# A change to a kernel

A Trainium2 kernel in Tile. Each change is traced through the code before it is run; then its result is given, and at the end why.

## The inputs

From the reference program:

~~~python
D_MODEL = 1024
BATCH = 1
SEQ = 1024
DEPTH = 1
CTX_LEN = 256
GRID_W = 64
SSD_D_INNER = 2 * D_MODEL
SSD_HEADDIM = 64
SSD_HEADS = SSD_D_INNER // SSD_HEADDIM
SSD_GROUPS = 8
SSD_HPG = SSD_HEADS // SSD_GROUPS
SSD_STATE = 128
SSD_CHUNK = 128
CONV_K = 4
CONV_LEFT = 2
LRU_WIDTH = D_MODEL
LRU_BLOCKS = 8
LRU_BLOCK_W = LRU_WIDTH // LRU_BLOCKS
LRU_C = 8.0
MLP_HIDDEN = 4 * D_MODEL
N_BRANCH = 2
N_MOD = 6
DEEPNORM_ALPHA = (2 * DEPTH) ** 0.25
DEEPNORM_BETA = (8 * DEPTH) ** -0.25
LN_EPS = 1e-6
RMS_EPS = 1e-5
SSD_BC_W = SSD_GROUPS * SSD_STATE
SSD_XB = SSD_D_INNER + SSD_BC_W
SSD_XBC = SSD_D_INNER + 2 * SSD_BC_W
SSD_DT = 2 * SSD_HEADS
O_DT = SSD_XB
O_LRU = O_DT + SSD_DT
STATE_COLS = O_LRU + LRU_WIDTH
O_C = STATE_COLS
O_Z = O_C + SSD_BC_W
O_LRU_GATE = O_Z + SSD_D_INNER
O_MERGE = O_LRU_GATE + LRU_WIDTH
IN_COLS = O_MERGE + N_BRANCH * D_MODEL
kernel_name = 'hybrid_ssd_rglru_dit_block'
_first_inputs = setup_inputs
_narrow_inputs = setup_inputs
~~~

The reference program's inputs, by name, type and shape:

~~~text
x: float32 [1, 1024, 1024]
c: float32 [1, 1024]
ctx: float32 [1, 256, 1024]
c_ctx: float32 [1024]
w_mod: float32 [1, 1024, 6144]
b_mod: float32 [1, 6144]
w_in: float32 [1, 1024, 10304]
b_gate: float32 [1, 2048]
ssd_conv_w: float32 [1, 4, 4096]
ssd_conv_b: float32 [1, 4096]
ssd_dt_bias: float32 [1, 2, 32]
ssd_a_log: float32 [1, 2, 32]
ssd_d: float32 [1, 32]
ssd_norm_w: float32 [1, 2048]
lru_conv_w: float32 [1, 4, 1024]
lru_conv_b: float32 [1, 1024]
lru_wa: float32 [1, 2, 8, 128, 128]
lru_ba: float32 [1, 2, 1024]
lru_wi: float32 [1, 2, 8, 128, 128]
lru_bi: float32 [1, 2, 1024]
lru_lambda: float32 [1, 2, 1024]
w_br_ssd: float32 [1, 2048, 1024]
w_br_lru: float32 [1, 1024, 1024]
w_out: float32 [1, 1024, 1024]
ln1_g: float32 [1, 1024]
ln1_b: float32 [1, 1024]
w_mlp1: float32 [1, 1024, 4096]
b_mlp1: float32 [1, 4096]
w_mlp2: float32 [1, 4096, 1024]
b_mlp2: float32 [1, 1024]
ln2_g: float32 [1, 1024]
ln2_b: float32 [1, 1024]
~~~

## The kernel

This version passes the check below. Parts that the changes do not touch are left out, as marked.

~~~python
import math
from contextlib import ExitStack
import concourse.bass as bass
import concourse.tile as tile
from concourse import mybir
from concourse._compat import with_exitstack
from concourse.masks import make_identity
F32 = mybir.dt.float32
F32R = mybir.dt.float32r
AF = mybir.ActivationFunctionType
OP = mybir.AluOpType
PSUM = bass.MemoryType.PSUM
DRAM = bass.MemoryType.DRAM
D = 1024
S = 1024
CT = 256
TT = S + CT
KT = D // 128
ALPHA = 2.0 ** 0.25
LN_EPS = 1e-6
RMS_EPS = 1e-5
BIG = 1e30
GK = math.sqrt(2.0 / math.pi)
BACC = dict(dynamic_dma_scratch_size=1024)
T_X, T_B, T_LRU, T_C, T_Z, T_G, T_M = 0, 16, 24, 32, 40, 56, 64
VEC = {}
# ... lines 27 to 32 left out
NVEC = _n
ROWS = {"bm2": 0, "bm5": 1, "ln1g": 2, "ln1b": 3, "ln2g": 4, "ln2b": 5, "bmlp2": 6}
def _log1p_poly(deg=11):
    import numpy as np
    n = 400
    x = 0.5 + 0.5 * np.cos(np.pi * (np.arange(n) + 0.5) / n)
    ch = np.polynomial.chebyshev.Chebyshev.fit(x, np.log1p(x) / x, deg, domain=[0, 1])
    return [float(v) for v in ch.convert(kind=np.polynomial.Polynomial).coef]
LOG1P = _log1p_poly()
def _ap(t, off, dims):
    return bass.AP(tensor=t.tensor, offset=t.offset + off, ap=dims)
@with_exitstack
def tile_hybrid_layer(ctx: ExitStack, tc: tile.TileContext, x, xc, wmod, win, wdt, lruw, wbs, wbl,
                      wout, w1, w2, vecs, rows, out, dbg=None, stop=None):
    nc = tc.nc
    V, A, P, G, Q = nc.vector, nc.scalar, nc.tensor, nc.gpsimd, nc.sync
    dbg = dbg or {}
    cst = ctx.enter_context(tc.tile_pool(name="cst", bufs=1))
    wp = ctx.enter_context(tc.tile_pool(name="wp", bufs=2))
    evp = ctx.enter_context(tc.tile_pool(name="evp", bufs=4))
    ps = ctx.enter_context(tc.tile_pool(name="ps", bufs=1, space=PSUM))
    dr = ctx.enter_context(tc.tile_pool(name="dr", bufs=1, space=DRAM))
    def acc(shape=(128, 512), name="acc"):
        return ps.tile(list(shape), F32, tag="acc", bufs=4, name=name)
    def misc(shape, name="misc"):
        return ps.tile(list(shape), F32, tag="misc", bufs=1, name=name)
    vt = cst.tile([128, NVEC], F32, name="vt")
    Q.dma_start(vt, vecs)
    def vec(k, i=0, n=1):
        return vt[:, VEC[k][0] + i:VEC[k][0] + i + n]
    ident = cst.tile([128, 128], F32, name="ident")
    make_identity(nc, ident)
    ones = cst.tile([128, 128], F32, name="ones")
    V.memset(ones, 1.0)
    tiny = cst.tile([128, 1], F32, name="tiny")
    G.memset(tiny, 1e-30)
    mhalf = cst.tile([128, 16], F32, name="mhalf")
    G.memset(mhalf, -0.5)
    def rsqrt_small(dst, src, eps, n, scale=1.0):
        V.tensor_scalar(dst, src, scale, eps, op0=OP.mult, op1=OP.add)
        G.tensor_tensor(dst, dst, mhalf[:, :n], op=OP.pow)
    def split(pool, tag, src, shape, bufs=2, hi_on=None):
        hi = pool.tile(list(shape), F32R, tag=tag + "h", bufs=bufs, name=tag + "h")
        lo = pool.tile(list(shape), F32R, tag=tag + "l", bufs=bufs, name=tag + "l")
        A.activation(hi, src, AF.Copy)
        V.tensor_tensor(lo, src, hi.bitcast(F32), op=OP.subtract)
        return hi, lo
    def load_w(src):
        with tc.high_priority(offset=100):
            raw = wp.tile([128, 8, 128], F32, tag="wr", bufs=2, name="wr")
            Q.dma_start(raw, src)
            return split(wp, "w", raw, [128, 8, 128])
    def mm3(pt, wh, wl, mh, ml, first, last):
        P.matmul(pt, wh, mh, start=first, stop=False)
        P.matmul(pt, wh, ml, start=False, stop=False)
        P.matmul(pt, wl, mh, start=False, stop=last)
    start = ctx.enter_context(ExitStack())
    hs_ = ctx.enter_context(ExitStack())
    hp = hs_.enter_context(tc.tile_pool(name="hp", bufs=16))
    sp_ = start.enter_context(tc.tile_pool(name="st", bufs=2, side="right", reuse_waits="tile"))
    sc = cst.tile([128, KT, 2], F32, name="sc")
    tnh = sp_.tile([128, 16], F32, name="tnh")
# ... lines 95 to 97 left out
    def layer_norm_stats(xt, pool):
        st6 = pool.tile([128, 2, 6], F32, name="st6", bufs=3)
        for j in range(2):
            V.bn_stats(st6[:, j], xt[:, j * 512:(j + 1) * 512])
        mv = pool.tile([128, 4], F32, name="mv", bufs=3)
        V.bn_aggr(mv[:, 0:2], st6.rearrange("p a b -> p (a b)"))
        rsqrt_small(mv[:, 2:3], mv[:, 1:2], LN_EPS, 1)
        return mv
    mps = [ps.tile([2, 512], F32, tag=("acc", "acc", "acc", "misc")[j], bufs=(4, 4, 4, 1)[j], name="mps") for j in range(4)]
    xts = []
    for k in range(10):
        if k < KT:
            wm = sp_.tile([128, 2, 1024], F32, name="wm", bufs=4)
# ... lines 111 to 114 left out
        xt = sp_.tile([128, D], F32, name="xt", bufs=10)
# ... lines 116 to 119 left out
    mrow = sp_.tile([2, 2048], F32, name="mrow", bufs=1)
# ... lines 121 to 125 left out
    modc = cst.tile([128, 16, 2], F32, name="modc")
    V.tensor_tensor(modc, mcp, vec("bm0", 0, 16)[:, :, None].to_broadcast([128, 16, 2]), op=OP.add)
    V.tensor_scalar(modc[:, 8:16], modc[:, 8:16], 1.0, None, op0=OP.add)
    hh, hl = [], []
    for k in range(KT):
        hh.append(hp.tile([128, TT], F32R, tag="h", name=f"hh{k}"))
        hl.append(hp.tile([128, TT], F32R, tag="h", name=f"hl{k}"))
    for seg in range(3):
        i0, n = (0, 4) if seg == 0 else (4, 4) if seg == 1 else (8, 2)
        for k in range(KT):
            tp = ps.tile([128, 512], F32, tag="y", bufs=3, name="tp")
# ... lines 137 to 140 left out
            hf = sp_.tile([128, 512], F32, name="hf", bufs=3)
# ... lines 142 to 150 left out
    sp_ = a1.enter_context(tc.tile_pool(name="dtp", bufs=1, side="right", reuse_waits="tile"))
# ... lines 152 to 154 left out
    SEGS = ((0, 512), (512, 512), (1024, 256))
    def proj(src, segs, cb):
        wh, wl = load_w(src)
        for s in segs:
            o, n = SEGS[s]
            pt = acc((128, n))
            for k in range(KT):
                mm3(pt, wh[:, k], wl[:, k], hh[k][:, o:o + n], hl[k][:, o:o + n], k == 0, k == KT - 1)
            cb(s, o, n, pt)
    cw = cst.tile([128, 160], F32, name="cw")
    V.tensor_scalar(cw, vec("cw", 0, 160), 0.5, None, op0=OP.mult)
    hb = cst.tile([128, 48], F32, name="hb")
    V.tensor_scalar(hb[:, 0:16], vec("bgate", 0, 16), 0.5, None, op0=OP.mult)
    V.tensor_scalar(hb[:, 16:48], vec("ba", 0, 32), 0.5, None, op0=OP.mult)
    def softplus(dst, v, e, p):
        A.activation(e, v, AF.Abs)
        A.activation(e, e, AF.Exp, scale=-1.0)
        V.tensor_scalar(p, e, LOG1P[-1], None, op0=OP.mult)
        for cf in reversed(LOG1P[:-1]):
            V.scalar_tensor_tensor(p, p, cf, e, op0=OP.add, op1=OP.mult)
        V.scalar_tensor_tensor(dst, v, 0.0, p, op0=OP.max, op1=OP.add)
    spc = cst.tile([128, 2, 16], F32, name="spc")
    nl = sp_.tile([128, 16], F32, name="nl")
    V.tensor_scalar(nl, vec("lam", 0, 16), -1.0, None, op0=OP.mult)
    softplus(spc[:, 0], nl, sp_.tile([128, 16], F32, name="lame"), sp_.tile([128, 16], F32, name="lamp"))
    V.tensor_scalar(spc[:, 1], spc[:, 0], -4.0, None, op0=OP.mult)
    V.tensor_scalar(spc[:, 0], spc[:, 0], 2.0, None, op0=OP.mult)
    def conv(pt, s, dst, w, b):
        n = 512 if s < 2 else 256
        A.activation(dst, pt, AF.Identity, bias=b, scale=w[2])
        L = 64 if s < 2 else 256
        pv = pt.rearrange("p (r l) -> p r l", l=L)
        dv = dst.rearrange("p (r l) -> p r l", l=L)
        for k, sh in ((1, 1), (0, 2), (3, -1)):
            if sh > 0:
                V.scalar_tensor_tensor(dv[:, :, sh:], pv[:, :, :L - sh], w[k], dv[:, :, sh:], op0=OP.mult, op1=OP.add)
            else:
                V.scalar_tensor_tensor(dv[:, :, :L + sh], pv[:, :, -sh:], w[k], dv[:, :, :L + sh], op0=OP.mult, op1=OP.add)
    tbl = hs_.enter_context(tc.tile_pool(name="tbl", bufs=1))
    wst = tbl.tile([128, 10, 64], F32, name="wst")
    dec = tbl.tile([128, 9, 64], F32, name="dec")
    ncumT = tbl.tile([128, 5, 128], F32, name="cumT")
    dcum = dr.tile([16, 4, 1024], F32, name="dcum")
    decum = dr.tile([16, 4, 1024], F32, name="decum")
    KF = [8, 9, 0, 1, 2, 3, 4, 5, 6]
    KB = [9, 8, 7, 6, 5, 4, 3, 2, 1]
    def dt_tables():
        wdh, wdl = load_w(wdt)
        dtv = sp_.tile([128, 640], F32, name="dtv", bufs=1)
# ... lines 204 to 213 left out
        dt = sp_.tile([128, 640], F32, name="dt", bufs=1)
        e, p = sp_.tile([128, 640], F32, name="dte", bufs=1), sp_.tile([128, 640], F32, name="dtp", bufs=1)
        softplus(dt, dtv, e, p)
        aneg = cst.tile([128, 1], F32, name="aneg")
        A.activation(aneg, vec("alog"), AF.Exp)
        V.tensor_scalar(aneg, aneg, -1.0, None, op0=OP.mult)
        V.tensor_scalar(dtv, dt, aneg, None, op0=OP.mult)
# ... lines 221 to 224 left out
        tot = sp_.tile([128, 5], F32, name="tot", bufs=1)
# ... lines 226 to 238 left out
        for t_, d_ in ((cum, dcum), (ecum, decum)):
# ... lines 240 to 242 left out
        dtot = dr.tile([5, 128], F32, name="dtot")
# ... lines 244 to 248 left out
        V.tensor_tensor(cum, cum, dt, op=OP.subtract)
# ... lines 250 to 256 left out
        V.tensor_tensor(tmp, totb, cumT, op=OP.subtract)
        for h_ in range(2):
# ... lines 259 to 265 left out
        for nm, t_ in (("cumT", cumT), ("wst", wst), ("dec", dec)):
# ... lines 267 to 270 left out
    dyl = dr.tile([8, 128, 1024], F32, name="dyl")
    dmg = dr.tile([16, 128, 1024], F32, name="dmg")
    lp = a1.enter_context(tc.tile_pool(name="lp", bufs=2, side="right", reuse_waits="tile"))
    def merge_tile(m):
        def cb(s, o, n, pt):
            t_ = evp.tile([128, 512], F32, tag="ev", name="mg")
            A.activation(t_, pt, AF.Tanh, bias=hb[:, m:m + 1], scale=0.5)
            Q.dma_start(dmg[m][:, o:o + n], t_)
        proj(win[T_M + m], (0, 1), cb)
    def lru_block(b):
        lw = lp.tile([128, 4, 128], F32, name="lw")
        Q.dma_start(lw, lruw[b])
        u = lp.tile([128, TT], F32, name="u")
# ... lines 284 to 288 left out
        for d_ in range(2):
            i = d_ * 8 + b
            tr = lp.tile([128, TT], F32, name="tr", bufs=3)
            ti = lp.tile([128, TT], F32, name="ti")
            a = lp.tile([128, TT], F32, name="a")
            for q, dst, col in ((0, tr, 16 + i), (1, ti, 32 + i)):
                for s, (o, n) in enumerate(SEGS):
                    pt = ps.tile([128, n], F32, tag="y", bufs=3, name="gp")
# ... lines 297 to 315 left out
        def gate(s, o, n, pt):
            q = lp.tile([128, 512], F32, name="gq", bufs=2)
            A.activation(q, pt, AF.Square, scale=math.sqrt(0.044715 * GK))
            V.scalar_tensor_tensor(q, q, GK, pt, op0=OP.add, op1=OP.mult)
            A.activation(q, q, AF.Tanh)
            V.scalar_tensor_tensor(q, q, 1.0, pt, op0=OP.add, op1=OP.mult)
            V.tensor_tensor(q, q, hs[0][:, o:o + n], op=OP.mult)
            Q.dma_start(dyl[b][:, o:o + n], q)
        proj(win[T_G + b], (0, 1), gate)
    mod34 = cst.tile([128, 16], F32, name="mod34")
    drow = dr.tile([2, 1024], F32, name="drow")
    def mod_chunk(cidx):
        ma = lp.tile([128, 1024], F32, name="ma", bufs=1)
        for k in range(KT):
            wm = lp.tile([128, 1024], F32, name="wm2", bufs=2)
# ... lines 331 to 343 left out
        else:
            j = 0 if cidx == 2 else 1
            row = lp.tile([1, 1024], F32, name="mrow", bufs=1)
# ... lines 347 to 365 left out
    du = dr.tile([16, 128, 1024], F32, name="du")
    dss = dr.tile([8, 1024], F32, name="dss")
    drs = dr.tile([8, 1024], F32, name="drs")
    a2 = ExitStack()
    gp = a2.enter_context(tc.tile_pool(name="gp", bufs=2, side="right", reuse_waits="tile"))
    def conv_silu(ch, dst):
        w = [cw[:, ch * 4 + k:ch * 4 + k + 1] for k in range(4)]
        def cb(s, o, n, pt):
            v = dst[:, o:o + n]
            conv(pt, s, v, w, cw[:, 128 + ch:129 + ch])
            th = gp.tile([128, n], F32, tag="th", name="th")
            A.activation(th, v, AF.Tanh)
            V.scalar_tensor_tensor(v, th, 1.0, v, op0=OP.add, op1=OP.mult)
        return cb
    def to_token(src, dst):
        for c0 in (0, 4, 8):
            n = min(4, 10 - c0)
            tp = misc((128, n, 128))
            for c in range(n):
                P.transpose(tp[:, c], src[:, (c0 + c) * 128:(c0 + c + 1) * 128], ident)
            A.activation(dst[:, c0:c0 + n], tp, AF.Copy)
    zts = {}
    def z_tile(t):
        zts[t] = gp.tile([128, S], F32, name="z", bufs=2)
        def zcb(s, o, n, pt, zt=zts[t]):
            A.activation(zt[:, o:o + n], pt, AF.Tanh, scale=0.5)
            V.scalar_tensor_tensor(zt[:, o:o + n], zt[:, o:o + n], 1.0, pt, op0=OP.add, op1=OP.mult)
        proj(win[T_Z + t], (0, 1), zcb)
    z_tile(0)
    for g in range(8):
        bf = gp.tile([128, TT], F32, name="bf", bufs=1)
        proj(win[T_B + g], (0, 1, 2), conv_silu(16 + g, bf))
        bt = gp.tile([128, 10, 128], F32, name="bt", bufs=1)
        to_token(bf, bt)
        xf = {}
        xf[0] = gp.tile([128, TT], F32, name="xf", bufs=3)
        proj(win[T_X + 2 * g], (0, 1, 2), conv_silu(2 * g, xf[0]))
        cf = gp.tile([128, S], F32, name="cf")
        proj(win[T_C + g], (0, 1), conv_silu(24 + g, cf))
        cb = gp.tile([128, 8, 128], F32, name="cb", bufs=1)
# ... lines 406 to 410 left out
        xf[1] = gp.tile([128, TT], F32, name="xf", bufs=3)
        proj(win[T_X + 2 * g + 1], (0, 1, 2), conv_silu(2 * g + 1, xf[1]))
        sqs = {}
        for tl in range(2):
# ... lines 415 to 417 left out
            xt = gp.tile([128, 10, 128], F32, name="xtm", bufs=1)
            to_token(xf[tl], xt)
            H = gp.tile([128, 9, 2, 128], F32, name="H", bufs=1)
            for k0 in range(0, 9, 2):
                n = min(2, 9 - k0)
                xs = gp.tile([128, 2, 2, 128], F32, name="xs", bufs=2)
# ... lines 424 to 442 left out
            for hf_ in range(2):
                y = [ps.tile([128, 512], F32, tag="y", bufs=3, name="y") for _ in range(3)]
                E = gp.tile([128, 2, 512], F32, name="E", bufs=1)
# ... lines 446 to 448 left out
                for p in range(4):
                    c = hf_ * 4 + p
                    if p % 2 == 0:
                        R = gp.tile([128, 4, 256], F32, name="R", bufs=2)
# ... lines 453 to 458 left out
                    L = gp.tile([128, 4, 128], F32, name="L", bufs=2)
# ... lines 460 to 463 left out
                    M = gp.tile([128, 2, 128], F32, name="M", bufs=2)
# ... lines 465 to 473 left out
                u = gp.tile([128, 512], F32, name="u", bufs=2)
# ... lines 475 to 479 left out
                sq = gp.tile([128, 512], F32, name="sq", tag=f"sq{tl}", bufs=2 - tl)
                A.activation(sq, u, AF.Square)
                sqs[tl, hf_] = sq
                if tl == 1:
# ... lines 484 to 486 left out
                    rr = gp.tile([1, 512], F32, tag="th", name="rr")
# ... lines 488 to 494 left out
        r8 = gp.tile([128, 8], F32, name="r8")
        Q.dma_start(r8, _ap(dss, g * 1024, [[8, 128], [1, 8]]))
        rsqrt_small(r8, r8, RMS_EPS, 8, scale=1.0 / 256.0)
# ... lines 498 to 502 left out
    bp = bx.enter_context(tc.tile_pool(name="bp", bufs=2, side="right", reuse_waits="tile"))
    dgl = dr.tile([8, 128, 1024], F32, name="dgl")
    yx = ExitStack()
    yp = yx.enter_context(tc.tile_pool(name="yp", bufs=1, side="right", reuse_waits="tile"))
    yh, yl = [], []
    for k in range(KT):
        raw = bp.tile([128, 1024], F32, tag="ur", name="yraw")
        Q.dma_start(raw, dyl[k])
        a_, b_ = (yp.tile([128, 1024], F32R, name=f"{n_}{k}") for n_ in ("yh", "yl"))
        A.activation(a_, raw, AF.Copy)
        V.tensor_tensor(b_, raw, a_.bitcast(F32), op=OP.subtract)
        yh.append(a_)
        yl.append(b_)
    for m in range(8):
        wh, wl = load_w(wbl[m])
        for hf_ in range(2):
# ... lines 519 to 522 left out
            tg = evp.tile([128, 512], F32, tag="ev", name="tg")
# ... lines 524 to 526 left out
    def load_u(t0, pool):
        hi, lo = [], []
        for t in range(t0, t0 + 8):
            raw = bp.tile([128, 1024], F32, tag="ur", name="uraw")
            Q.dma_start(raw, du[t])
            if t % 2 == 0:
                rb = bp.tile([128, 1024], F32, tag="rb", name="rb", bufs=1)
                Q.dma_start(rb, _ap(drs, (t // 2) * 1024, [[0, 128], [1, 1024]]))
            V.scalar_tensor_tensor(raw, raw, vec("normw", t), rb, op0=OP.mult, op1=OP.mult)
            a_ = pool.tile([128, 1024], F32R, name=f"uh{t}")
            b_ = pool.tile([128, 1024], F32R, name=f"ul{t}")
# ... lines 538 to 542 left out
    def br_ssd(m, kh, uh, ul, cb):
        wh, wl = load_w(_ap(wbs, m * 128 * 2048 + kh * 1024, [[2048, 128], [1, 1024]]))
        for hf_ in range(2):
            sl = slice(hf_ * 512, hf_ * 512 + 512)
            pt = acc()
            for k in range(KT):
                mm3(pt, wh[:, k], wl[:, k], uh[k][:, sl], ul[k][:, sl], k == 0, k == KT - 1)
            cb(hf_, sl, pt)
    hs_.close()
    lx = ExitStack()
    uh, ul = load_u(0, lx.enter_context(tc.tile_pool(name="up1", bufs=1, reuse_waits="tile")))
    dp1 = dr.tile([8, 128, 1024], F32, name="dp1")
    def part(m):
        def cb(hf_, sl, pt):
            t_ = evp.tile([128, 512], F32, tag="ev", name="p1")
            A.activation(t_, pt, AF.Copy)
            Q.dma_start(dp1[m][:, sl], t_)
        return cb
# ... lines 561 to 564 left out
    uh, ul = load_u(8, bx.enter_context(tc.tile_pool(name="up2", bufs=1, side="right", reuse_waits="tile")))
    cx = ExitStack()
    mhA = ctx.enter_context(tc.tile_pool(name="mha", bufs=16, reuse_waits="tile"))
    wx = ExitStack()
    wo = wx.enter_context(tc.tile_pool(name="wo", bufs=1, reuse_waits="tile"))
    dm = dr.tile([8, 128, 512], F32, name="dm")
    mhh, mhl, oh, ol = {}, {}, [], []
    def merge(m):
        def cb(hf_, sl, pt):
            p1, tg, gl = (evp.tile([128, 512], F32, tag="ev", name=n_) for n_ in ("p1", "tg", "gl"))
            Q.dma_start(p1, dp1[m][:, sl])
            Q.dma_start(tg, dmg[m][:, sl])
            Q.dma_start(gl, dgl[m][:, sl])
            V.tensor_tensor(p1, p1, pt, op=OP.add)
            V.scalar_tensor_tensor(tg, tg, 1.0, p1, op0=OP.add, op1=OP.mult)
            V.tensor_tensor(gl, gl, tg, op=OP.add)
            if hf_ == 0:
                mhh[0, m], mhl[0, m] = split(mhA, "mh", gl, [128, 512], bufs=8)
            else:
                Q.dma_start(dm[m], gl)
        return cb
    def load_wo(k):
        raw = wp.tile([128, 1024], F32, tag="wr", bufs=2, name="woraw")
        Q.dma_start(raw, wout[k])
        V.scalar_tensor_tensor(raw, raw, 0.5, mx2, op0=OP.mult, op1=OP.mult)
        a_ = wo.tile([128, 1024], F32R, name=f"oh{k}")
        b_ = wo.tile([128, 1024], F32R, name=f"ol{k}")
        A.activation(a_, raw, AF.Copy)
        V.tensor_tensor(b_, raw, a_.bitcast(F32), op=OP.subtract)
        oh.append(a_)
        ol.append(b_)
    for m in range(8):
        br_ssd(m, 1, uh, ul, merge(m))
        if m == 0:
            mx2 = bp.tile([128, 1024], F32, tag="rb", name="mx2", bufs=1)
            Q.dma_start(mx2, _ap(drow, 0, [[0, 128], [1, 1024]]))
        load_wo(m)
    bx.close()
    hx = ExitStack()
    mhB = hx.enter_context(tc.tile_pool(name="mhb", bufs=16, side="right", reuse_waits="tile"))
    cp = cx.enter_context(tc.tile_pool(name="cp", bufs=2, side="right", reuse_waits="tile"))
    for k in range(KT):
        raw = evp.tile([128, 512], F32, tag="ev", name="mraw")
        Q.dma_start(raw, dm[k])
        mhh[1, k], mhl[1, k] = split(mhB, "mh", raw, [128, 512], bufs=8)
    NX = 5
    def brow(pool, nm, tag=None, bufs=1):
        r = pool.tile([128, 1024], F32, name="r" + nm, tag=tag or "r" + nm, bufs=bufs)
        src = _ap(drow, (nm == "mx5") * 1024, [[0, 128], [1, 1024]]) if nm[:2] == "mx" else \
            _ap(rows, ROWS[nm] * 1024, [[0, 128], [1, 1024]])
        Q.dma_start(r, src)
        return r
    dx1 = dr.tile([8, 128, 1024], F32, name="dx1")
    ln1g, ln1b = brow(cp, "ln1g"), brow(cp, "ln1b")
    b2r = brow(cp, "bmlp2")
    V.scalar_tensor_tensor(b2r, b2r, 1.0 / ALPHA, brow(cp, "mx5", "x1", NX), op0=OP.mult, op1=OP.mult)
    def final_norm(xs_, g_, b_, pool, i):
        st6 = pool.tile([128, 2, 6], F32, name="st6", bufs=3)
        for j in range(2):
            V.bn_stats(st6[:, j], xs_[j])
        mv = pool.tile([128, 4], F32, name="mv", bufs=3)
        V.bn_aggr(mv[:, 0:2], st6.rearrange("p a b -> p (a b)"))
        rsqrt_small(mv[:, 2:3], mv[:, 1:2], LN_EPS, 1)
        for j in range(2):
            sl = slice(j * 512, j * 512 + 512)
            if j:
                V.scalar_tensor_tensor(xs_[j], xs_[j], mv[:, 0:1], g_[:, sl], op0=OP.subtract, op1=OP.mult)
                V.scalar_tensor_tensor(xs_[j], xs_[j], mv[:, 2:3], b_[:, sl], op0=OP.mult, op1=OP.add)
            else:
                V.scalar_tensor_tensor(xs_[j], xs_[j], mv[:, 0:1], g_[:, sl], op0=OP.subtract, op1=OP.mult)
                A.activation(xs_[j], xs_[j], AF.Copy, scale=mv[:, 2:3])
                G.tensor_tensor(xs_[j], xs_[j], b_[:, sl], op=OP.add)
            Q.dma_start(out[i * 128:(i + 1) * 128, sl], xs_[j])
    def normalize(dst, xt, pool):
        mv = layer_norm_stats(xt, pool)
        V.scalar_tensor_tensor(mv[:, 3:4], mv[:, 0:1], -1.0, mv[:, 2:3], op0=OP.mult, op1=OP.mult)
        A.activation(dst, xt, AF.Identity, bias=mv[:, 3:4], scale=mv[:, 2:3])
    def affine_norm(xt, g_, b_, pool):
        mv = layer_norm_stats(xt, pool)
        V.scalar_tensor_tensor(xt, xt, mv[:, 0:1], g_, op0=OP.subtract, op1=OP.mult)
        V.scalar_tensor_tensor(xt, xt, mv[:, 2:3], b_, op0=OP.mult, op1=OP.add)
    da = dr.tile([32, 128, 1024], F32, name="da")
    KH = KT // 2
    NF = 5
    ALL = slice(0, 512)
    def block_tiles(pool, tag, bufs):
        return [pool.tile([128, 512], F32R, tag=tag + c, name=tag + c, bufs=bufs) for c in "hl"]
    def split_to(dst, sl, src):
        A.activation(dst[0][:, sl], src, AF.Copy)
        V.tensor_tensor(dst[1][:, sl], src, dst[0][:, sl].bitcast(F32), op=OP.subtract)
    def prod(w, b, tag="acc", bufs=4):
        pt = ps.tile([128, 512], F32, tag=tag, bufs=bufs, name="pd")
        for k in range(KH):
            mm3(pt, w[0][:, k], w[1][:, k], b[k][0], b[k][1], k == 0, k == KH - 1)
        return pt
    def act(m, th, src):
        r = evp.tile([128, 512], F32, tag="ev", name="r")
        A.activation(r, src, AF.Relu, bias=vec("bm1p", m))
        A.activation(r, r, AF.Square)
        Q.dma_start(da[m][:, th * 512:th * 512 + 512], r)
    def plus(a, b, pool=None, nm="xo"):
        c = pool.tile([128, 512], F32, name=nm, bufs=2) if pool else evp.tile([128, 512], F32, tag="ev", name=nm)
        V.tensor_tensor(c, a, b, op=OP.add)
        return c
    def first_weights(p, pool, bufs, rp):
        with tc.high_priority(offset=100):
            raw = rp.tile([128, 8, 128], F32, tag="wr", bufs=2, name="wr")
            Q.dma_start(raw, w1[2 * p])
            return *split(pool, "w", raw, [128, 8, 128], bufs=bufs), raw
    def first(p, wh, wl, xa):
        A.activation(xa, prod((wh[:, :KH], wl[:, :KH]), B11), AF.Copy)
        act(2 * p, 0, plus(xa, prod((wh[:, KH:], wl[:, KH:]), B21)))
    def prep(p, pool, raw=None):
        with tc.high_priority(offset=100):
            raws = [raw]
            for m in (2 * p, 2 * p + 1)[raw is not None:]:
                r_ = (wp if p % 2 or p == 0 else md).tile([128, 8, 128], F32, tag="wr", bufs=2, name="wr")
                Q.dma_start(r_, w1[m])
                raws.append(r_)
            r11, r12, r21, r22 = (r[:, h_ * KH:h_ * KH + KH] for r in raws[-2:] for h_ in range(2))
            if pool is not None:
                ts = [[pool.tile([128, KH, 128], F32R, tag="x" + c, name="x" + c) for c in "hl"] for _ in range(5)]
            else:
                ts = [[pl.tile([128, 8, 128], F32R, tag="w" + c, name="w" + c, bufs=b_) for c in "hl"]
                      for pl, b_ in ((wp, 2), (wp, 2), (wf, NF - 2))]
                ts = [[t_[:, h_ * KH:h_ * KH + KH] for t_ in pr] for pr in ts for h_ in range(2)][:5]
            def put(i, v):
                A.activation(ts[i][0], v, AF.Copy)
                V.tensor_tensor(ts[i][1], v, ts[i][0].bitcast(F32), op=OP.subtract)
            put(2, r22)
            G.tensor_tensor(r22, r21, r22, op=OP.add)
            put(1, r22)
            G.tensor_tensor(r21, r11, r21, op=OP.subtract)
            put(3, r21)
            G.tensor_tensor(r11, r22, r11, op=OP.subtract)
            put(0, r11)
            G.tensor_tensor(r12, r12, r11, op=OP.subtract)
            put(4, r12)
        return ts
    def others(p, xa, w, late=None):
        m0, m1 = 2 * p, 2 * p + 1
        p6 = prod(w[0], T2)
        if late is None:
            u2 = plus(xa, p6, md, "xu")
        p5 = prod(w[1], T1, "y", 3)
        if late is None:
            u4 = plus(u2, p5, md, "xv")
        p4 = prod(w[2], T4, "y", 3)
        if late is not None:
            late()
            u2 = plus(xa, p6, md, "xu")
            u4 = plus(u2, p5, md, "xv")
        u3 = plus(u2, prod(w[3], T3), md, "xw")
        act(m1, 1, plus(u3, p5))
        act(m1, 0, plus(u3, p4))
        act(m0, 1, plus(u4, prod(w[4], B22)))
    B11, B21 = ([block_tiles(mhA, "mh", 8) for k in range(KH)] for _ in range(2))
    def h2_tile(k, hf):
        tp = misc((128, 512), "tp") if len(toks) == 1 else ps.tile([128, 512], F32, tag="y", bufs=3, name="tp")
        for j in range(4):
            P.transpose(tp[:, j * 128:j * 128 + 128], toks[-1][j][:, k * 128:k * 128 + 128], ident)
        A.activation(hf, tp, AF.Identity, bias=mod34[:, k:k + 1], scale=mod34[:, 8 + k:9 + k])
        return hf
    toks = []
    for th in range(2):
        tok = []
        for i in range(4):
            ti = th * 4 + i
            xt = cp.tile([128, 1024], F32, name="x1", bufs=NX)
            Q.dma_start(xt, x[ti * 128:(ti + 1) * 128, :])
            for n_ in range(2):
                pt = ps.tile([128, 512], F32, tag="y", bufs=3, name="op")
# ... lines 737 to 744 left out
            xn = cp.tile([128, 1024], F32, tag="x1", name="xn", bufs=NX)
            normalize(xn, xt, cp)
            G.tensor_tensor(xt, xt, b2r, op=OP.add)
            Q.dma_start(dx1[ti], xt)
            tok.append(xn)
        toks.append(tok)
        if th == 0:
            for k in range(KT):
                hf = h2_tile(k, evp.tile([128, 512], F32, tag="ev", name="hf"))
# ... lines 754 to 756 left out
    tb = dx.enter_context(tc.tile_pool(name="tb", bufs=12, reuse_waits="tile"))
    wf = cx.enter_context(tc.tile_pool(name="wf", bufs=NF - 2, side="right", reuse_waits="tile"))
    xas = []
    for p in range(NF):
        wh, wl, _ = first_weights(p, wp if p < 2 else wf, 2 if p < 2 else NF - 2, wp)
        xas.append(tb.tile([128, 512], F32, name="xa", bufs=NF))
        first(p, wh, wl, xas[p])
    w0 = prep(0, None)
    tx = ExitStack()
    tt = tx.enter_context(tc.tile_pool(name="tt", bufs=2, reuse_waits="tile"))
    B22, T3 = ([block_tiles(mhB, "mh", 8) for k in range(KH)] for _ in range(2))
    T1, T2, T4 = ([block_tiles(tb, "t", 12) for k in range(KH)] for _ in range(3))
    rws = [cp.tile([128, 2, 512], F32, tag="r" + n_, name="rw", bufs=1) for n_ in ("ln1g", "ln1b", "bmlp2")]
    r12, r21, r22 = [], [], []
    sums = []
    b2t = wp.tile([128, 2, 512], F32, tag="wr", bufs=2, name="b2t")
    for k in range(KH):
        sums.append(tt.tile([128, 512], F32, name="b1", bufs=KH))
        G.tensor_tensor(sums[k], B11[k][0].bitcast(F32), B11[k][1].bitcast(F32), op=OP.add)
    with tc.high_priority(offset=2000):
        for k in range(KH):
            b12, b22 = ((rws[k][:, j] if k < 3 else b2t[:, j]) for j in range(2))
            h2_tile(k, b12)
            h2_tile(KH + k, b22)
            b11 = sums[k]
            V.tensor_tensor(b11, b12, b11, op=OP.subtract)
            split_to(T1[k], ALL, b11)
            V.tensor_tensor(b11, b22, b11, op=OP.subtract)
            split_to(T2[k], ALL, b11)
            G.tensor_tensor(b11, B21[k][0].bitcast(F32), b11, op=OP.subtract)
            G.tensor_tensor(b11, b11, B21[k][1].bitcast(F32), op=OP.add)
            G.tensor_tensor(b12, b22, b12, op=OP.subtract)
            r12.append(b12)
            r21.append(b11)
            r22.append(b22)
        for dst, src in ((T4, r21), (T3, r12), (B22, r22)):
            for k in range(KH):
                split_to(dst[k], ALL, src[k])
    tx.close()
    cx.close()
    mx = dx.enter_context(tc.tile_pool(name="mx", bufs=10, side="right", reuse_waits="tile"))
    md = dx.enter_context(tc.tile_pool(name="md", bufs=2, side="right", reuse_waits="tile"))
    for p in range(16):
        if p < NF:
            others(p, xas[p], w0 if p == 0 else prep(p, mx))
            continue
        wh, wl, raw = first_weights(p, wp, 2, wp if p % 2 else md)
        if p < 15:
            xa = tb.tile([128, 512], F32, name="xa", bufs=NF)
            first(p, wh, wl, xa)
            others(p, xa, prep(p, mx, raw))
        else:
            xa = md.tile([128, 512], F32, name="xu", bufs=2)
            others(p, xa, prep(p, mx, raw), lambda: first(p, wh, wl, xa))
    dx.close()
    hx.close()
    def wino(kts, chunks, raw0, raw1, opr, load_l, load_r, accs, preset, fin):
        a = dict(zip((1, 5, 6, 7, 2, 4, 3), accs))
        it = iter(kts)
        for q, ch in enumerate(chunks):
            last = q == len(chunks) - 1
            with tc.high_priority(offset=HPO):
                ks = [(next(it), next(it)) for _ in range(ch)]
                b0 = [(load_l(k[0], raw0()), load_r(k[0], raw0())) for k in ks]
                b1 = [(load_l(k[1], raw1()), load_r(k[1], raw1())) for k in ks]
            H0, H1 = slice(0, 512), slice(512, 1024)
            a11, a21 = ([t[0][:, h_] for t in b0] for h_ in (H0, H1))
            a12, a22 = ([t[0][:, h_] for t in b1] for h_ in (H0, H1))
            b11, b12 = ([t[1][:, h_] for t in b0] for h_ in (H0, H1))
            b21, b22 = ([t[1][:, h_] for t in b1] for h_ in (H0, H1))
            s1 = [None] * ch
            def put(tag, src):
                hi, lo = (opr.tile([128, 512], F32R, tag=tag + c, name=tag + c, bufs=NOP) for c in "hl")
                A.activation(hi, src, AF.Copy)
                V.tensor_tensor(lo, src, hi.bitcast(F32), op=OP.subtract)
                return hi, lo
            def tt(dst, x_, y_, op):
                G.tensor_tensor(dst, x_, y_, op=op)
            def operands(n, j):
                if n == 1:
                    r_ = put("ol", a11[j]), put("or", b11[j])
                    s1[j] = evp.tile([128, 512], F32, tag="ev", name="s1")
                    tt(b11[j], b12[j], b11[j], OP.subtract)
                    tt(s1[j], a21[j], a22[j], OP.add)
                    tt(a21[j], a11[j], a21[j], OP.subtract)
                elif n == 5:
                    r_ = put("ol", s1[j]), put("or", b11[j])
                    tt(a11[j], s1[j], a11[j], OP.subtract)
                    tt(b11[j], b22[j], b11[j], OP.subtract)
                    tt(b12[j], b22[j], b12[j], OP.subtract)
                elif n == 6:
                    r_ = put("ol", a11[j]), put("or", b11[j])
                elif n == 7:
                    r_ = put("ol", a21[j]), put("or", b12[j])
                elif n == 2:
                    r_ = put("ol", a12[j]), put("or", b21[j])
                    tt(b21[j], b21[j], b11[j], OP.subtract)
                    tt(a12[j], a12[j], a11[j], OP.subtract)
                elif n == 4:
                    r_ = put("ol", a22[j]), put("or", b21[j])
                else:
                    r_ = put("ol", a12[j]), put("or", b22[j])
                return r_
            for ni, n in enumerate((1, 5, 6, 7, 2, 4, 3)):
                tags = [("acc", 4)] * 4 if (q * 7 + ni) % 2 == 0 else [("y", 3)] * 3 + [("misc", 1)]
                pts = [ps.tile([128, 512], F32, tag=t_, bufs=b_, name="wp") for t_, b_ in tags]
                for j in range(ch):
                    with tc.high_priority(offset=HPO):
                        (lh, ll), (rh, rl) = operands(n, j)
                    for i in range(4):
                        ts_ = slice(i * 128, i * 128 + 128)
                        mm3(pts[i], lh[:, ts_], ll[:, ts_], rh, rl, j == 0, j == ch - 1)
                for i in range(4):
                    if q == 0 and n not in preset:
                        A.activation(a[n][i], pts[i], AF.Copy)
                    else:
                        V.tensor_tensor(a[n][i], a[n][i], pts[i], op=OP.add)
                    if not last:
                        continue
                    if n == 1:
                        tt(a[2][i], a[2][i], a[1][i], OP.add)
                    elif n == 6:
                        tt(a[6][i], a[6][i], a[1][i], OP.add)
                    elif n == 7:
                        tt(a[7][i], a[7][i], a[6][i], OP.add)
                        tt(a[4][i], a[4][i], a[7][i], OP.add)
                        tt(a[6][i], a[6][i], a[5][i], OP.add)
                        tt(a[3][i], a[3][i], a[6][i], OP.add)
                        tt(a[5][i], a[5][i], a[7][i], OP.add)
                        fin(1, 1, i, a[5][i])
                    elif n != 5:
                        fin(*{2: (0, 0), 4: (1, 0), 3: (0, 1)}[n], i, a[n][i])
    HPO = 100
    NOP = 4
    opr = ctx.enter_context(tc.tile_pool(name="opr", bufs=NOP, reuse_waits="tile"))
    rw0 = ctx.enter_context(tc.tile_pool(name="rw0", bufs=8, reuse_waits="tile"))
    rg = ctx.enter_context(tc.tile_pool(name="mlr", bufs=1, side="right", reuse_waits="tile"))
    mx5 = brow(rg, "mx5")
    chunks = [3, 3, 3, 3, 2]
    n1 = [0]
    def raw0():
        return rw0.tile([128, 1024], F32, tag="k0", name="k0", bufs=8)
    def raw1():
        n1[0] += 1
        if n1[0] % 8 < 6:
            return wp.tile([128, 1024], F32, tag=("wr", "wh", "wl")[n1[0] % 8 // 2], name="k1", bufs=2)
        return rg.tile([128, 1024], F32, name="k1", bufs=2)
    def load_a(m, t_):
        Q.dma_start(t_, da[m])
        return t_
    def load_w2(m, t_):
        Q.dma_start(t_, w2[m])
        G.tensor_tensor(t_, t_, mx5, op=OP.mult)
        return t_
    accs = []
    for n in (1, 5, 6, 7, 2, 4, 3):
        accs.append([mhA.tile([128, 512], F32, tag="mhh" if n in (1, 5) else "mhl", name="ma", bufs=8) if n in (1, 5, 6, 7) else
                     rg.tile([128, 512], F32, name="ma", bufs=12) for i in range(4)])
    dxs = []
    for n, (r_, c_) in ((2, (0, 0)), (4, (1, 0)), (3, (0, 1))):
        for i in range(4):
            t_ = accs[{2: 4, 4: 5, 3: 6}[n]][i]
            Q.dma_start(t_, dx1[r_ * 4 + i][:, c_ * 512:c_ * 512 + 512])
            A.activation(t_, t_, AF.Copy, scale=ALPHA)
    macc = [[None, None] for _ in range(8)]
    def fin(r_, c_, i, t_):
        macc[r_ * 4 + i][c_] = t_
        if r_ and c_:
            r1 = evp.tile([128, 512], F32, tag="ev", name="r1")
            Q.dma_start(r1, dx1[4 + i][:, 512:])
            V.scalar_tensor_tensor(t_, r1, ALPHA, t_, op0=OP.mult, op1=OP.add)
    wino(range(28), chunks, raw0, raw1, opr, load_a, load_w2, accs, (2, 3, 4), fin)
    ln2g, ln2b = brow(rg, "ln2g", bufs=1), brow(rg, "ln2b", bufs=1)
    ops = []
    for m in range(28, 32):
        o_ = []
        for ld, tg in ((load_a, "ol"), (load_w2, "or")):
            raw = ld(m, raw1())
            if m < 30:
                hi, lo = (raw0().bitcast(F32R) for _ in "hl")
                A.activation(hi, raw, AF.Copy)
                V.tensor_tensor(lo, raw, hi.bitcast(F32), op=OP.subtract)
                o_.append([(hi[:, h_ * 512:h_ * 512 + 512], lo[:, h_ * 512:h_ * 512 + 512]) for h_ in range(2)])
            else:
                w_ = []
                for h_ in range(2):
                    hi, lo = (opr.tile([128, 512], F32R, tag=tg + c, name=tg + c, bufs=NOP) for c in "hl")
                    sl = slice(h_ * 512, h_ * 512 + 512)
                    A.activation(hi, raw[:, sl], AF.Copy)
                    V.tensor_tensor(lo, raw[:, sl], hi.bitcast(F32), op=OP.subtract)
                    w_.append((hi, lo))
                o_.append(w_)
        ops.append(o_)
    for i in range(8):
        ts_ = slice(i % 4 * 128, i % 4 * 128 + 128)
        for n_ in range(2):
            pt = ps.tile([128, 512], F32, tag="y", bufs=3, name="mo")
            for j, (la, rb) in enumerate(ops):
                mm3(pt, la[i // 4][0][:, ts_], la[i // 4][1][:, ts_], rb[n_][0], rb[n_][1], j == 0, j == 3)
            V.tensor_tensor(macc[i][n_], macc[i][n_], pt, op=OP.add)
        final_norm(macc[i], ln2g, ln2b, rg, i)
def layout(inp):
    import numpy as np
# ... lines 960 to 967 left out
    v = {"c": col(f("c")[0]), "cctx": col(f("c_ctx")), "bm0": col(bm[0]), "bm1": col(bm[1]),
# ... lines 969 to 972 left out
         "dtb": np.tile(f("ssd_dt_bias")[0].reshape(64, 1), (2, 1)),
         "alog": np.tile(f("ssd_a_log")[0].reshape(64, 1), (2, 1))}
    tiles = lambda w: w.reshape(w.shape[0] // 128, 128, w.shape[1] // 128, 128).transpose(2, 1, 0, 3)
    wa, wi2 = f("lru_wa")[0], f("lru_wi")[0]
    arr = {
        "x": f("x")[0], "xc": f("ctx")[0],
        "wmod": f("w_mod")[0].reshape(8, 128, 6, 1024).transpose(2, 0, 1, 3),
        "win": tiles(wi),
        "wdt": np.tile(w_in[:, 3072:3136], (1, 2)).reshape(8, 128, 128).transpose(1, 0, 2),
# ... lines 982 to 985 left out
        "vecs": np.concatenate([v[k] for k in VEC], axis=1),
        "rows": np.stack([bm[2], bm[5], f("ln1_g")[0], f("ln1_b")[0], f("ln2_g")[0], f("ln2_b")[0], f("b_mlp2")[0]]),
    }
    return {k: np.ascontiguousarray(a) for k, a in arr.items()}
def kernel(**inputs):
    import concourse.bacc as _bacc
    import concourse.tile as _tile
    from concourse.bass_utils import run_bass_kernel_spmd as _run
    arrs = layout(inputs)
    nc = _bacc.Bacc("TRN2", target_bir_lowering=False, num_devices=1, **BACC)
    args = [nc.dram_tensor(f"in_{k}_dram", a.shape, mybir.dt.from_np(a.dtype), kind="ExternalInput").ap()
            for k, a in arrs.items()]
    args.append(nc.dram_tensor("out_0_dram", (S, D), F32, kind="ExternalOutput").ap())
    with _tile.TileContext(nc) as tc:
        tile_hybrid_layer(tc, *args)
    r = _run(nc, [{f"in_{k}_dram": a for k, a in arrs.items()}], core_ids=[0])
    return r.results[0]["out_0_dram"].reshape(1, S, D)
~~~

## The check

Each version is built for the chip and then run in the instruction-level simulator with its race detector on. The run must end, and the outputs must be finite and agree with the reference within bounds. A version can fail by a data race, a semaphore race, a deadlock, NaN or inf, wrong values, a read of memory that it has not written, or a refusal by the build. The simulator fills memory that was never written with NaN and refuses most reads of bytes that still belong to an earlier tile. Tile gives a tile its slot at its first write; tiles of one tag take their slots in the order in which the code first writes them, while other ready work may be reordered; a deadlock over slots is found when the kernel is built.

## Change 1, to the kernel above

~~~diff
--- before.py
+++ after.py
@@ -643,7 +643,7 @@
         mv = layer_norm_stats(xt, pool)
         V.scalar_tensor_tensor(xt, xt, mv[:, 0:1], g_, op0=OP.subtract, op1=OP.mult)
         V.scalar_tensor_tensor(xt, xt, mv[:, 2:3], b_, op0=OP.mult, op1=OP.add)
-    da = dr.tile([32, 128, 1024], F32, name="da")
+    da = [dr.tile([128, 1024], F32, name=f"da{m}") for m in range(32)]
     KH = KT // 2
     NF = 5
     ALL = slice(0, 512)
@@ -810,12 +810,12 @@
             others(p, xa, prep(p, mx, raw), lambda: first(p, wh, wl, xa))
     dx.close()
     hx.close()
-    def wino(kts, chunks, raw0, raw1, opr, load_l, load_r, accs, preset, fin):
+    def wino(kts, chunks, raw0, raw1, opr, load_l, load_r, accs, preset, fin, hook):
         a = dict(zip((1, 5, 6, 7, 2, 4, 3), accs))
         it = iter(kts)
         for q, ch in enumerate(chunks):
             last = q == len(chunks) - 1
-            with tc.high_priority(offset=HPO):
+            with tc.high_priority(offset=HPO if q else HP0):
                 ks = [(next(it), next(it)) for _ in range(ch)]
                 b0 = [(load_l(k[0], raw0()), load_r(k[0], raw0())) for k in ks]
                 b1 = [(load_l(k[1], raw1()), load_r(k[1], raw1())) for k in ks]
@@ -861,11 +861,13 @@
                 tags = [("acc", 4)] * 4 if (q * 7 + ni) % 2 == 0 else [("y", 3)] * 3 + [("misc", 1)]
                 pts = [ps.tile([128, 512], F32, tag=t_, bufs=b_, name="wp") for t_, b_ in tags]
                 for j in range(ch):
-                    with tc.high_priority(offset=HPO):
+                    with tc.high_priority(offset=HPO if q or n > 1 else HP0):
                         (lh, ll), (rh, rl) = operands(n, j)
                     for i in range(4):
                         ts_ = slice(i * 128, i * 128 + 128)
                         mm3(pts[i], lh[:, ts_], ll[:, ts_], rh, rl, j == 0, j == ch - 1)
+                if q == 0 and n == 1:
+                    hook(0)
                 for i in range(4):
                     if q == 0 and n not in preset:
                         A.activation(a[n][i], pts[i], AF.Copy)
@@ -873,51 +875,48 @@
                         V.tensor_tensor(a[n][i], a[n][i], pts[i], op=OP.add)
                     if not last:
                         continue
-                    if n == 1:
-                        tt(a[2][i], a[2][i], a[1][i], OP.add)
-                    elif n == 6:
+                    if n == 6:
                         tt(a[6][i], a[6][i], a[1][i], OP.add)
                     elif n == 7:
                         tt(a[7][i], a[7][i], a[6][i], OP.add)
-                        tt(a[4][i], a[4][i], a[7][i], OP.add)
                         tt(a[6][i], a[6][i], a[5][i], OP.add)
-                        tt(a[3][i], a[3][i], a[6][i], OP.add)
                         tt(a[5][i], a[5][i], a[7][i], OP.add)
                         fin(1, 1, i, a[5][i])
-                    elif n != 5:
+                    elif n in (2, 4, 3):
+                        tt(a[n][i], a[n][i], a[{2: 1, 4: 7, 3: 6}[n]][i], OP.add)
                         fin(*{2: (0, 0), 4: (1, 0), 3: (0, 1)}[n], i, a[n][i])
-    HPO = 100
+                if last and n == 2:
+                    hook(1)
+    HPO, HP0 = 100, 200
     NOP = 4
+    rw0 = ctx.enter_context(tc.tile_pool(name="rw0", bufs=8, reuse_waits="tile"))
     opr = ctx.enter_context(tc.tile_pool(name="opr", bufs=NOP, reuse_waits="tile"))
-    rw0 = ctx.enter_context(tc.tile_pool(name="rw0", bufs=8, reuse_waits="tile"))
+    ac = ctx.enter_context(tc.tile_pool(name="mlc", bufs=12, side="right", reuse_waits="tile"))
     rg = ctx.enter_context(tc.tile_pool(name="mlr", bufs=1, side="right", reuse_waits="tile"))
-    mx5 = brow(rg, "mx5")
+    k1s = [rg.tile([128, 1024], F32, name="k1", bufs=2) for _ in range(2)]
+    with tc.high_priority(offset=HP0):
+        mx5 = brow(rg, "mx5")
+    ln2g, ln2b = (rg.tile([128, 1024], F32, name="r" + n_) for n_ in ("ln2g", "ln2b"))
     chunks = [3, 3, 3, 3, 2]
     n1 = [0]
     def raw0():
         return rw0.tile([128, 1024], F32, tag="k0", name="k0", bufs=8)
     def raw1():
         n1[0] += 1
-        if n1[0] % 8 < 6:
-            return wp.tile([128, 1024], F32, tag=("wr", "wh", "wl")[n1[0] % 8 // 2], name="k1", bufs=2)
-        return rg.tile([128, 1024], F32, name="k1", bufs=2)
+        if n1[0] % 8 in (5, 6):
+            return k1s.pop(0) if k1s else rg.tile([128, 1024], F32, name="k1", bufs=2)
+        return wp.tile([128, 1024], F32, tag={1: "wr", 2: "wr", 3: "wh", 4: "wl", 7: "wh", 0: "wl"}[n1[0] % 8], name="k1", bufs=2)
     def load_a(m, t_):
         Q.dma_start(t_, da[m])
         return t_
     def load_w2(m, t_):
         Q.dma_start(t_, w2[m])
-        G.tensor_tensor(t_, t_, mx5, op=OP.mult)
+        (V if m in (0,2,4,*range(1,40,2)) else G).tensor_tensor(t_, t_, mx5, op=OP.mult)
         return t_
     accs = []
     for n in (1, 5, 6, 7, 2, 4, 3):
         accs.append([mhA.tile([128, 512], F32, tag="mhh" if n in (1, 5) else "mhl", name="ma", bufs=8) if n in (1, 5, 6, 7) else
-                     rg.tile([128, 512], F32, name="ma", bufs=12) for i in range(4)])
-    dxs = []
-    for n, (r_, c_) in ((2, (0, 0)), (4, (1, 0)), (3, (0, 1))):
-        for i in range(4):
-            t_ = accs[{2: 4, 4: 5, 3: 6}[n]][i]
-            Q.dma_start(t_, dx1[r_ * 4 + i][:, c_ * 512:c_ * 512 + 512])
-            A.activation(t_, t_, AF.Copy, scale=ALPHA)
+                     ac.tile([128, 512], F32, name="ma", bufs=12) for i in range(4)])
     macc = [[None, None] for _ in range(8)]
     def fin(r_, c_, i, t_):
         macc[r_ * 4 + i][c_] = t_
@@ -925,29 +924,38 @@
             r1 = evp.tile([128, 512], F32, tag="ev", name="r1")
             Q.dma_start(r1, dx1[4 + i][:, 512:])
             V.scalar_tensor_tensor(t_, r1, ALPHA, t_, op0=OP.mult, op1=OP.add)
-    wino(range(28), chunks, raw0, raw1, opr, load_a, load_w2, accs, (2, 3, 4), fin)
-    ln2g, ln2b = brow(rg, "ln2g", bufs=1), brow(rg, "ln2b", bufs=1)
     ops = []
-    for m in range(28, 32):
-        o_ = []
-        for ld, tg in ((load_a, "ol"), (load_w2, "or")):
-            raw = ld(m, raw1())
-            if m < 30:
-                hi, lo = (raw0().bitcast(F32R) for _ in "hl")
-                A.activation(hi, raw, AF.Copy)
-                V.tensor_tensor(lo, raw, hi.bitcast(F32), op=OP.subtract)
-                o_.append([(hi[:, h_ * 512:h_ * 512 + 512], lo[:, h_ * 512:h_ * 512 + 512]) for h_ in range(2)])
-            else:
-                w_ = []
-                for h_ in range(2):
-                    hi, lo = (opr.tile([128, 512], F32R, tag=tg + c, name=tg + c, bufs=NOP) for c in "hl")
-                    sl = slice(h_ * 512, h_ * 512 + 512)
-                    A.activation(hi, raw[:, sl], AF.Copy)
-                    V.tensor_tensor(lo, raw[:, sl], hi.bitcast(F32), op=OP.subtract)
-                    w_.append((hi, lo))
-                o_.append(w_)
-        ops.append(o_)
-    for i in range(8):
+    def hook(late):
+        if late:
+            for t_, n_ in ((ln2g, "ln2g"), (ln2b, "ln2b")):
+                Q.dma_start(t_, _ap(rows, ROWS[n_] * 1024, [[0, 128], [1, 1024]]))
+            for m in range(28, 32):
+                o_ = []
+                for ld, tg in ((load_a, "ol"), (load_w2, "or")):
+                    raw = ld(m, raw1())
+                    if m < 30:
+                        hi, lo = (raw0().bitcast(F32R) for _ in "hl")
+                        A.activation(hi, raw, AF.Copy)
+                        V.tensor_tensor(lo, raw, hi.bitcast(F32), op=OP.subtract)
+                        o_.append([(hi[:, h_ * 512:h_ * 512 + 512], lo[:, h_ * 512:h_ * 512 + 512]) for h_ in range(2)])
+                    else:
+                        w_ = []
+                        for h_ in range(2):
+                            hi, lo = (opr.tile([128, 512], F32R, tag=tg + c, name=tg + c, bufs=NOP) for c in "hl")
+                            sl = slice(h_ * 512, h_ * 512 + 512)
+                            A.activation(hi, raw[:, sl], AF.Copy)
+                            V.tensor_tensor(lo, raw[:, sl], hi.bitcast(F32), op=OP.subtract)
+                            w_.append((hi, lo))
+                        o_.append(w_)
+                ops.append(o_)
+            return
+        for n, (r_, c_) in ((2, (0, 0)), (4, (1, 0)), (3, (0, 1))):
+            for i in range(4):
+                t_ = accs[{2: 4, 4: 5, 3: 6}[n]][i]
+                Q.dma_start(t_, dx1[r_ * 4 + i][:, c_ * 512:c_ * 512 + 512])
+                A.activation(t_, t_, AF.Copy, scale=ALPHA)
+    wino(range(28), chunks, raw0, raw1, opr, load_a, load_w2, accs, (2, 3, 4), fin, hook)
+    for i in (0, 4, 1, 5, 2, 6, 3, 7):
         ts_ = slice(i % 4 * 128, i % 4 * 128 + 128)
         for n_ in range(2):
             pt = ps.tile([128, 512], F32, tag="y", bufs=3, name="mo")
~~~

### Trace

1. Hunks in order.
- `da` becomes 32 DRAM tiles named `da{m}`, each [128,1024].
- `wino` gains `hook`; loads of chunk 0 get priority `HP0`.
- Operands of q=0, n=1 get `HP0`; `hook(0)` follows their matmuls.
- The final combination moves to n=2, 4, 3; `hook(1)` is called at `last and n == 2`.
- Pools: `rw0` before `opr`, new pool `ac` (tag "ma", 12), `k1s`, early `tile()` calls for `ln2g`, `ln2b`; `raw1` gets a new tag map; `load_w2` picks V or G; the preset loads move into `hook(0)`.
- The tail loads m=28..31 move into `hook(1)`: tags wr, wh, wl, k1, k0, olh/oll/orh/orl. The final loop order changes.

2. `da`. `act` writes `da[m][:, th*512:...]` for both halves: `first` gives (2p,0), `others` gives (2p,1), (2p+1,0), (2p+1,1). `load_a` reads `da[m]` later in program order. Each name is its own tag, so every byte read has a writer under the same name.

3. `hook(0)`. Are the presets written before their first read? `a[2]`, `a[4]`, `a[3]` are first read at q=0, n=2 in `V.tensor_tensor(a[n][i], a[n][i], pts[i], op=OP.add)`. `hook(0)` runs at n=1, earlier. Twelve tiles use `bufs=12`, one slot each. `dx1[r_*4+i]` was stored in the `th` loop.

4. Algebra of the last chunk. n=6: a6 = P6+P1. n=7: a7 = P7+a6, then a6 += P5, then a5 += a7. n=2: a2 += a1. n=4: a4 += a7. n=3: a3 += a6 (which holds P5). The old code added the same values, and a1, a6, a7 are not written after n=7. The sums agree.

5. `load_w2` engine. Odd m and 0, 2, 4 go to V. Both inputs are fp32 SBUF tiles starting at partition 0, legal for `tensor_tensor`. `mx5` is loaded by `brow` before any use.

6. `raw1` slots. Chunk 0 has calls 1..6: wr, wr, wh, wl, k1, k1; at most two per tag against `bufs=2`. Chunk 1 has calls 7..12: wh, wl, wr, wr, wh, wl. Chunk 2 has 13..18: k1, k1, wh, wl, wr, wr. Chunk 3 has 19..24: wh, wl, k1, k1, wh, wl. Chunk 4 has 25..28: wr, wr, wh, wl. No chunk needs more than two of a tag, and an earlier chunk frees its tiles without the later one. The hook makes calls 29..36: 29 and 30 are k1 (m=28), 31 wh and 32 wl (m=29), 33 and 34 wr (m=30), 35 wh and 36 wl (m=31).

7. What chunk 4 still holds when `hook(1)` runs. `ks` = (24,25), (26,27). `b1[0]` = (call 25 wr, call 26 wr), `b1[1]` = (27 wh, 28 wl). After n=2, n=4 reads `a22[j]`, `b21[j]` and n=3 reads `a12[j]`, `b22[j]`: all four tiles stay live through n=3. So both wr slots are held until `operands(3, 0)` has run its puts: `put("ol", a12[j]), put("or", b22[j])`.

8. m=28 and 29. Calls 29, 30 take k1 slots last used by chunk 3, which are free. Calls 31, 32 take the second wh and wl slots, free after chunk 3. Their hi/lo come from `raw0()`: 8 tiles in a tag of 8 slots, while chunk 4's four `b0` tiles hold four. When do those free? `a11` is last read at n=2 (`tt(a12[j], a12[j], a11[j], ...)`), `a21` at n=7, `b11` at n=2 (`tt(b21[j], b21[j], b11[j], ...)`), `b12` at n=7. All precede the hook, so 8 slots become available.

9. m=30, the wr tag. `raw = ld(30, raw1())` is call 33, tag "wr", first written by `Q.dma_start(t_, da[m])`. It needs a wr slot. Both are held by calls 25 and 26 (step 7). Call 25 frees only after the n=4, j=0 put of `a22[0]` and the n=3, j=0 put of `a12[0]`.

10. Can those puts run? Each writes new tiles of tags "olh" and "oll". The hook, earlier in the code, writes for m=30 `hi, lo = (opr.tile([128, 512], F32R, tag=tg + c, ...bufs=NOP)`, with `A.activation(hi, raw[:, sl], AF.Copy)`. Tiles of one tag are first written in code order. So the "olh" tile of n=4, j=0 is first written after the "olh" tile of m=30, h_=0. That tile's write reads call 33's data. Call 33 waits for a wr slot. The slot waits for the n=4 put. The chain returns to its start: put(n=4) needs hi(m=30), which needs DMA(call 33), which needs the release of call 25 or 26, and call 26 likewise waits on the "orh" puts of n=4 and n=3, ordered after hi of call 34. No order breaks it.

11. The opr count, independently. m=30 and m=31 each take two tiles per tag: four "olh", four "oll", four "orh", four "orl", with `NOP = 4`. They are read only by `mm3(pt, la[i // 4][0][:, ts_], ...)` in the final loop, over every i. Their release needs the matmuls for i=3 and i=7. The n=4 puts are the fifth tile of each tag. The final matmuls use `ps.tile([128, 512], F32, tag="y", bufs=3, name="mo")`. For q=4, n=4 has ni=5: 28+5 = 33, odd, so its `pts` are three "y" tiles and "misc". Those are first written before any "mo" tile in code order, by matmuls that need the n=4 operands. So "mo" waits on n=4's matmuls, which wait on an "olh" slot, which waits on "mo". In the old code this block came after `wino`, where the four slots were free to stay held. This is a second cycle that would stand even if the wr slots were free.

12. Remaining places. `ln2g`, `ln2b` have distinct names and are loaded in `hook(1)` before `final_norm`. The order (0,4,1,5,2,6,3,7) covers all eight rows, and `macc` is filled by `fin` for all four quadrants. Space: the tiles of "ma", k1, mx5 and ln2 are the same sizes as before, only split between `ac` and `rg`; `rw0` and `opr` swap places. The total cannot be formed from the printed lines, and no growth appears. `mhA` accumulators take four plus four in "mhh" and "mhl" as before.

13. Weighing. Values, writers and operands close cleanly in steps 2 to 8. Steps 10 and 11 give two slot cycles caused by placing the m=30, 31 splits before n=4 and n=3 of the last chunk; both hold on every schedule. A deadlock over slots is found when the kernel is built, before any simulation could show another fault. The forecast is a deadlock.

Verdict before the run: it deadlocks (chance of passing: 3 in 100).

### Result

The version deadlocked.

~~~text
DeadlockException: Deadlock detected!
Tile k1_19908 (needed by I-19909, InstDMACopy from kernel.py::910) is waiting for a slot of tag 'wr' of pool 'wp' (bufs=2); all of that tag's slots are held by k1_19580, k1_19582.
If the tiles on a line above must be live at the same time, raise bufs= for their tag or give some of them another tag.
  line 1007, in kernel: with _tile.TileContext(nc) as tc:
~~~

## Trying a fix

Steps 9 and 10 found it: k1_19908 is call 33 for m=30, and holders k1_19580 and k1_19582 of 'wr' are calls 25 and 26. The splits of m=30 and m=31 must follow n=3's puts, which also ends step 11's cycle.

~~~diff
--- before.py
+++ after.py
@@ -886,6 +886,6 @@
                         tt(a[n][i], a[n][i], a[{2: 1, 4: 7, 3: 6}[n]][i], OP.add)
                         fin(*{2: (0, 0), 4: (1, 0), 3: (0, 1)}[n], i, a[n][i])
-                if last and n == 2:
-                    hook(1)
+                if last and n in (2, 3):
+                    hook(n)
     HPO, HP0 = 100, 200
     NOP = 4
@@ -928,7 +928,8 @@
     def hook(late):
         if late:
-            for t_, n_ in ((ln2g, "ln2g"), (ln2b, "ln2b")):
-                Q.dma_start(t_, _ap(rows, ROWS[n_] * 1024, [[0, 128], [1, 1024]]))
-            for m in range(28, 32):
+            if late == 2:
+                for t_, n_ in ((ln2g, "ln2g"), (ln2b, "ln2b")):
+                    Q.dma_start(t_, _ap(rows, ROWS[n_] * 1024, [[0, 128], [1, 1024]]))
+            for m in (28, 29) if late == 2 else (30, 31):
                 o_ = []
                 for ld, tg in ((load_a, "ol"), (load_w2, "or")):
~~~

After n=2 only m=28 and m=29 are prepared, in k1, the second wh and wl slots, and eight k0 slots whose last readers precede the hook. After n=3 the wr slots drain without later work, and m=30 and m=31 take exactly four opr tiles per tag. No tile or pool is added. The remaining risk is a second fault hidden by the deadlock, such as a race in the reordered tail, which the printed dependencies do not suggest. Chance of passing: 88 in 100.

The patched version passed the check.

The pass confirms that m=28 and m=29 can be prepared after n=2 and the rest after n=3; the patched version was not run on a chip. The patch cures the fault, and it gives up placing the preparation of m=30 and m=31 ahead of n=4 and n=3; their splits now come after n=3's puts, though n=3's matmuls may still be running. "must follow n=3's puts" holds only with the tags' present slot counts and the present tag map of `raw1`: more "wr" slots and a larger `NOP` were another way, untested for space.

## Why change 1 failed

The deciding rule is in the check's description: tiles of one tag are first written in code order. Here the block's first writes of "olh" and "orh" stood ahead of the puts that free the "wr" slots it waited for, so neither could come first. A block may wait for a slot that later code frees, as long as the freeing instructions do not wait in turn on the block. In the original kernel these splits stood after `wino`, where no later put of the "ol" and "or" tags followed. Raising `bufs` for "wr" alone would leave step 11's cycle (not run).

On a chip. The build stops while the instructions are being ordered, so no program exists and nothing reaches a chip.

The trace in hindsight. The forecast was right; steps 9 and 10 decided it. The call map of step 6 and the count 28+5 = 33 recount correctly. Step 3 is wrong on its first reads: each of the three accumulators is first read in `hook(0)`, in place, by `A.activation(t_, t_, AF.Copy, scale=ALPHA)` after its DMA, and of the three only `a[2]` is next read at q=0, n=2, while `a[4]` and `a[3]` are next read at n=4 and n=3 of that chunk; all three of these later reads still follow `hook(0)`.

Step 11, "They are read only by `mm3`", is false: the "olh" and "orh" tiles are also read in the hook by `V.tensor_tensor(lo, raw[:, sl], hi.bitcast(F32), op=OP.subtract)`. Their last readers remain the final matmuls, so that cycle stands by the code, though no run showed it alone.

Step 12 compared tile sizes only, since the total could not be formed from the printed lines. The deadlock left the values and the slots of m=28 and m=29 of this version unrun; the patched version, which keeps those lines, passed and bears out steps 2, 4, 5 and 8 and the conclusions of steps 3 and 12.

To carry over. When a block of loads and splits moves earlier into a loop, list for each tag it uses which tiles still hold slots there and which later instructions release them. Then check whether those releasing instructions wait, directly or through other tiles, on the moved block, as they do when they first write tiles of a tag that the block writes ahead of them. Count also the slots that the block's own tiles keep while later code still needs that tag.
